# A change to a kernel

A Trainium2 kernel in raw Bass. Each change is traced through the code before it is run; then its result is given, and at the end why.

## The inputs

From the reference program:

~~~python
D_MODEL = 1024
BATCH = 1
SEQ = 512
DEPTH = 2
QBLK = 128
NORM_EPS = 1e-6
ROPE_BASE = 10000.0
MAX_POS_OFFSET = 4096
A_HEADS = 8
A_HEAD_DIM = 64
IDX_HEADS = 4
IDX_DIM = 64
DSA_TOPK = 256
A_WIDTH = A_HEADS * A_HEAD_DIM
B_HEADS = 4
B_QK_DIM = 64
B_V_DIM = 128
RET_CHUNK = 128
B_WIDTH = B_HEADS * B_V_DIM
C_HEADS = 4
C_QK_DIM = 64
C_V_DIM = 128
C_WIDTH = C_HEADS * C_V_DIM
D_HEADS = 8
D_NOPE_DIM = 64
D_ROPE_DIM = 32
D_V_DIM = 64
D_Q_LORA = 256
D_KV_LORA = 128
D_WIDTH = D_HEADS * D_V_DIM
EVEN_MIX_WIDTH = A_WIDTH + B_WIDTH
ODD_MIX_WIDTH = C_WIDTH + D_WIDTH
EVEN_WIDTHS = (A_WIDTH, A_WIDTH, A_WIDTH, A_WIDTH,
               IDX_HEADS * IDX_DIM, IDX_DIM, IDX_HEADS,
               B_HEADS * B_QK_DIM, B_HEADS * B_QK_DIM,
               B_WIDTH, B_WIDTH)
ODD_WIDTHS = (C_HEADS * 2 * C_QK_DIM, C_HEADS * 2 * C_QK_DIM,
              C_WIDTH, C_WIDTH,
              D_Q_LORA, D_KV_LORA, D_ROPE_DIM, D_WIDTH)
EVEN_IN = sum(EVEN_WIDTHS)
DEPTH_2 = 1
def setup_inputs(seed=0):
    out = dict(first_inputs(seed))
    for name, value in second_inputs(seed + 1).items():
        if name != "x":
            out[name + "_2"] = value
    return out
def setup_inputs(seed=0):
    import zlib
    import numpy as np
    out = dict(_drawn_inputs(seed))
    spreads = {}
    factors = {'diff_subln': 24.474,
     'mla_q_norm': 8.0,
     'mla_kv_norm': 8.0,
     'ffn1_norm_2': 4.303,
     'mix_norm_2': 2.78,
     'hgrn_lb_logits_2': 5.255,
     'hgrn_out_norm_2': 6.952,
     'gdn_out_norm_2': 5.898,
     'ffn2_norm_2': 4.919}
    for name, (base, spread) in spreads.items():
        noise = np.random.default_rng([zlib.crc32(name.encode()), seed]).standard_normal(out[name].shape)
        drawn = base * np.exp(spread * noise) if base else spread * noise
        out[name] = __import__('jax').numpy.asarray(drawn.astype(out[name].dtype))
    for name, factor in factors.items():
        out[name] = (out[name] * factor).astype(out[name].dtype)
    return out
~~~

## The kernel

This version passes the check below. Parts that the changes do not touch are left out, as marked.

~~~python
from contextlib import ExitStack
import numpy as np
import concourse.bass as bass
from concourse import mybir
F32 = mybir.dt.float32
I32 = mybir.dt.int32
ALU = mybir.AluOpType
ACT = mybir.ActivationFunctionType
AX = mybir.AxisListType
P = 128
T = 512
NT = T // P
D = 1024
KD = D // P
BANK = 512
BANKS = 8
ALL_BANKS = tuple(range(BANKS))
LOW_BANKS, HIGH_BANKS = (0, 1, 2, 3), (4, 5, 6, 7)
SIDE_BANKS = (4, 5)
WORK_BANKS = tuple(range(BANKS - 2))
# ... lines 21 to 74 left out
    at, n = {}, 0
    for k, v in out.items():
        at[k] = (n, n + v.shape[1])
# ... lines 78 to 82 left out
    at, n = {}, 0
    for k, c in GAIN_ROWS:
        at[k] = n
# ... lines 86 to 91 left out
        blk, at = [], 0
# ... lines 93 to 146 left out
class Program:
    def __init__(self, nc, ctx, A, out, stages):
# ... lines 149 to 159 left out
        self.conv_w = sb("conv_columns", [P, 4 * 32])
# ... lines 161 to 167 left out
        sem = lambda name: ctx.enter_context(nc.semaphore(name))
        self.sem = sem
# ... lines 170 to 197 left out
        self.steps = {"dve": sem("dve_step"), "act": sem("act_step"), }
        self.step_n = {"dve": 0, "act": 0}
        self.angles_reduced = sem("angles_reduced")
        self.branches_added = sem("branches_added")
        self.conv_done = sem("conv_done")
        self.conv_silu = sem("conv_silu")
# ... lines 204 to 244 left out
        self.decays_beta = sem("decays_beta")
# ... lines 246 to 254 stand in the diff
        self.output_deviations = sem("output_deviations")
# ... lines 256 to 268 left out
        self.banks_in_turn = ALL_BANKS
# ... lines 270 to 277 left out
    def const(self, name, n=None):
        a, b = self.const_at[name]
        return self.consts[:, a:b]
# ... lines 281 to 289 left out
    def next_bank(self, key, among=None):
        assert key not in self.jobs, key
        among = among or self.banks_in_turn
        at = self.pool_at.get(among, 0)
        self.pool_at[among] = at + 1
        bank = among[at % len(among)]
# ... lines 296 to 298 left out
    def bank(self, key):
        return self.psum[:, self.jobs[key][0], :]
# ... lines 301 to 304 left out
    def free_of(self, key):
        return self.bank_free[self.jobs[key][0]]
    def one_more(self, who):
        self.step_n[who] += 1
        return self.steps[who]
# ... lines 310 to 318 left out
def pe_transpose(K, pe, key, src, n_cols=P):
    bank = K.next_bank(key)
# ... lines 321 to 325 left out
def pe_token_major(K, pe, key, act, n_cols, k0=0, nk=KD, col=0, blk=None, started=False, tiles=range(NT)):
    slot = K.ring[:, blk % SLOTS]
    for t in tiles:
        bank = K.next_bank((key, t))
# ... lines 330 to 337 left out
def pe_feature_major(K, pe, key, act, cols, blk, started=False):
    slot = K.ring[:, blk % SLOTS]
    for n, c in enumerate(cols):
        bank = K.next_bank((key, n))
# ... lines 342 to 348 left out
def pe_square(K, pe, key, act, after=None):
# ... lines 350 to 353 left out
def pe_square_half(K, pe, key, act, blk, half, k0, nk, after=None):
    slot = K.ring[:, blk % SLOTS]
    for t in range(NT):
        bank = pe_fresh(K, pe, (key, half, t))
# ... lines 358 to 370 left out
def quarters(K, blk, nk, inner=None):
# ... lines 372 to 389 left out
def pe_seven(K, pe, key, blk, nk, act, weights, tokens, token_major, inner=None, late_tokens=False):
# ... lines 391 to 400 left out
        bank = pe_fresh(K, pe, (key, name))
# ... lines 402 to 416 left out
def dve_weight_sums(K, dve, blk, nk, weights, used, inner=None):
# ... lines 418 to 428 left out
def dve_token_sums(K, dve, act, nk, tokens, used=None, but_last=False):
# ... lines 430 to 446 left out
def dve_product(K, dve, key, name, out, other, op=ALU.add, scale=None, keep=False):
    key = (key, name)
    bank = K.bank(key)
    if len(out.shape) == 3:
        bank = pair(bank)
    dve.wait_ge(K.full_of(key), K.turn(key))
    if scale is None:
        ins = dve.tensor_tensor(out, other, bank, op)
    else:
        ins = dve.scalar_tensor_tensor(out, bank, scale, other, ALU.mult, ALU.add)
# ... lines 457 to 465 left out
def dve_seven_added(K, dve, key, quarter, copied, base, scale, between=None, finish=None):
# ... lines 467 to 489 left out
def dve_seven_fresh(K, dve, key, quarter, base, between=None):
# ... lines 491 to 501 left out
def mean_square(K, t, half=None):
# ... lines 503 to 525 left out
    key = ((s, "out"), half, t)
# ... lines 527 to 537 left out
    key = (s, "next", t, 0)
    act.wait_ge(K.full_of(key), K.turn(key))
    for c in range(4):
        ins = act.activation(K.h_t[:, c, t * P:(t + 1) * P], K.bank(key)[:, c * P:(c + 1) * P], ACT.Copy,
                             scale=K.gains[:, gain + c:gain + c + 1])
    ins.then_inc(K.free_of(key), 1)
def dve_next_evict(K, dve, s, t, gain):
    key = (s, "next", t, 1)
# ... lines 546 to 549 left out
def dve_shift(K, dve, at, t):
    dve.tensor_scalar(K.stat[:, at + 8 + t:at + 9 + t], K.stat[:, at + 2 * t:at + 2 * t + 1], EPS, None,
                      ALU.add).then_inc(K.means_shifted, 1)
# ... lines 553 to 558 left out
def dve_next_diagonal(K, dve, s, t):
# ... lines 560 to 562 left out
    dve.tensor_scalar(K.diag[:, t % 2, :], K.const("ident"), rate, None, ALU.mult).then_inc(K.diagonals, 1)
# ... lines 564 to 586 left out
def dve_residual_tail(K, dve, s, scale, following):
    for half in range(2):
        for t in range(NT):
# ... lines 590 to 592 left out
            dve.scalar_tensor_tensor(x, K.bank(key), scale, x, ALU.mult, ALU.add).then_inc(K.rows_added, 1)
# ... lines 594 to 606 left out
    name, at = NORM_GAINS[s]
# ... lines 608 to 619 left out
def sp_setup_rest(K, sp):
# ... lines 621 to 623 left out
    at = 0
    for name, n in (("diff_subln", 128), ("hgrn_out_norm_2", 128), ("gdn_out_norm_2", 128), ("gdn_a_log_2", 16),
                    ("gdn_dt_bias_2", 16)):
        sp.dma_start(K.small_rows[:, at:at + n], K.A[name][0:1, :].to_broadcast([P, n])).then_inc(K.consts_landed, 16)
        at += n
    lam = K.A["diff_lambda"].rearrange("a b c -> a (b c)")
    sp.dma_start(K.small_rows[:, at:at + 256], lam.to_broadcast([P, 256])).then_inc(K.consts_landed, 16)
CONST_DMAS = 2 + 6
def pe_setup(K, pe, s):
# ... lines 633 to 635 left out
    bank = K.next_bank("gains")
    n = GAIN_COUNT
    pe.transpose(bank[:, 0:n], stage[0:n, 0, :], K.const("ident")[0:n, 0:n])
    pe.transpose(bank[:, P:2 * P], stage[:, 1, :], K.const("ident")).then_inc(K.full_of("gains"), 1)
    after = pe_next_norm(K, pe, "setup")
# ... lines 641 to 675 left out
def dve_setup(K, dve, s):
    dve.memset(K.eps[:], EPS).then_inc(K.one_more("dve"), 1)
    dve.wait_ge(K.steps["dve"], K.step_n["dve"])
# ... lines 679 to 684 stand in the diff
            dve.wait_ge(K.full_of("gains"), K.turn("gains"))
# ... lines 686 to 688 left out
            dve.tensor_copy(K.conv_w[:], bank[:, P:2 * P]).then_inc(K.free_of("gains"), 1)
# ... lines 690 to 693 left out
def dve_angles(K, dve):
# ... lines 695 to 699 left out
    for t in range(NT):
        dve.tensor_scalar(ang[:, t, :], K.const("freq"), posf[:, t:t + 1], None, ALU.mult).then_inc(K.one_more("dve"), 1)
# ... lines 702 to 708 left out
    for n, quarter in ((0, 0.0), (1, 0.25)):
        dve.tensor_scalar(tmp[:, n, :], flat, 1.0 / two_pi, quarter, ALU.mult, ALU.add).then_inc(K.one_more("dve"), 1)
        dve.wait_ge(K.steps["dve"], K.step_n["dve"])
        dve.tensor_scalar(tmp[:, n, :], tmp[:, n, :], magic, None, ALU.add).then_inc(K.one_more("dve"), 1)
        dve.wait_ge(K.steps["dve"], K.step_n["dve"])
        dve.tensor_scalar(tmp[:, n, :], tmp[:, n, :], -magic, None, ALU.add).then_inc(K.one_more("dve"), 1)
        dve.wait_ge(K.steps["dve"], K.step_n["dve"])
        dve.scalar_tensor_tensor(red[:, n, :], tmp[:, n, :], -c1, flat, ALU.mult, ALU.add).then_inc(K.one_more("dve"), 1)
        dve.wait_ge(K.steps["dve"], K.step_n["dve"])
        dve.scalar_tensor_tensor(red[:, n, :], tmp[:, n, :], -c2, red[:, n, :], ALU.mult, ALU.add).then_inc(K.one_more("dve"), 1)
        dve.wait_ge(K.steps["dve"], K.step_n["dve"])
        dve.scalar_tensor_tensor(red[:, n, :], tmp[:, n, :], -c3, red[:, n, :], ALU.mult, ALU.add).then_inc(K.one_more("dve"), 1)
        dve.wait_ge(K.steps["dve"], K.step_n["dve"])
        dve.tensor_scalar(red[:, n, :], red[:, n, :], np.pi / 2 * n, 3.1415925, ALU.add, ALU.min).then_inc(K.one_more("dve"), 1)
        dve.wait_ge(K.steps["dve"], K.step_n["dve"])
        ins = dve.tensor_scalar(red[:, n, :], red[:, n, :], -3.1415925, None, ALU.max)
# ... lines 725 to 729 left out
    for n in range(2):
        a = K.small_rows[:, 416 + 128 * n:416 + 128 * n + 64]
        b = K.small_rows[:, 416 + 128 * n + 64:416 + 128 * (n + 1)]
        dve.tensor_tensor_reduce(out=tmp[:, 0, 0:64], in0=a, in1=b, scale=1.0, scalar=0.0,
                                                    op0=ALU.mult, op1=ALU.add, accum_out=K.lam[:, n:n + 1]).then_inc(K.one_more("dve"), 1)
        dve.wait_ge(K.steps["dve"], K.step_n["dve"])
    dve.tensor_copy(K.stat[:, 76:77], posf[:, 0:1]).then_inc(K.lambda_sums, 1)
def dve_lambda(K, dve):
# ... lines 738 to 740 left out
    dve.tensor_scalar(K.lam[:, 4:5], K.lam[:, 4:5], -LAM_INIT, None, ALU.add).then_inc(K.one_more("dve"), 1)
# ... lines 742 to 745 left out
    V = {}
# ... lines 747 to 758 left out
    V = ffn_views(K)
# ... lines 760 to 781 left out
def act_ffn(K, act, s):
    V = ffn_views(K)
# ... lines 784 to 786 left out
    for b in range(1, FFN_BLOCKS):
        gate = V["gates"][:, b % 2, 0:2 * T]
        key = ((s, b), "p1")
# ... lines 790 to 792 left out
        act.copy(V["copied"][:, 0, :], K.bank(key)).then_inc(K.free_of(key), 1)
# ... lines 794 to 796 left out
    before = ((s, FFN_BLOCKS - 1), "p2")
    for n in range(5):
        key = ((s, "out", n), "p1")
        act.wait_ge(K.full_of(key), K.turn(key))
        act.wait_ge(K.free_of(before), K.turn(before))
        act.activation(V["copied"][:, 0, :], K.bank(key), ACT.Copy, scale=0.5).then_inc(K.free_of(key), 1)
        before = ((s, "out", n), "p2")
# ... lines 804 to 826 left out
        key = ((s, "out"), 1, t)
# ... lines 828 to 841 left out
    V = ffn_views(K)
# ... lines 843 to 851 left out
        key = ((s, 0), 2 + n)
# ... lines 853 to 861 left out
        key = (s, b)
        both = V["gates"][:, b % 2, :].rearrange("p (q i t) -> p i q t", q=2, i=4)
# ... lines 864 to 885 left out
        key = (s, "out", n)
# ... lines 887 to 906 left out
    masked, at = K.carve(at, 2, T)
    probs, at = K.carve(at, 2, T)
    probs_t, at = K.carve(at, 2, T)
    return masked, probs, probs_t, at
def pe_attention(K, pe, tag, steps, bufs, beside=None):
# ... lines 912 to 944 left out
def act_attention(K, act, tag, steps, bufs, beside=None):
# ... lines 946 to 966 left out
def dve_attention(K, dve, tag, steps, bufs, beside=None):
# ... lines 968 to 996 left out
    key = (s, "mixed", kt)
# ... lines 998 to 1052 left out
    V, e = {}, 0
# ... lines 1054 to 1056 left out
        V[name], e = K.carve(e, *shape)
# ... lines 1058 to 1062 left out
        at = e
        V[name], e = K.carve(e, *shape)
# ... lines 1065 to 1071 left out
    steps = []
# ... lines 1073 to 1081 left out
EVEN_STREAMS = ("bqk", "bv", "ag", "bg")
# ... lines 1083 to 1086 left out
        key = (s, "index", i, h)
        bank = K.next_bank(key, HIGH_BANKS)
# ... lines 1089 to 1092 left out
def pe_even(K, pe, s):
    V = even_views(K)
    K.banks_in_turn = LOW_BANKS
# ... lines 1096 to 1117 left out
    K.banks_in_turn = LOW_BANKS
    fill = (None for name in EVEN_STREAMS for _ in pe_stream_token(K, pe, (s, name), K.h_t))
    def beside(m):
        pe_take(fill, 4)
        K.banks_in_turn = SIDE_BANKS
# ... lines 1123 to 1139 left out
        K.banks_in_turn = LOW_BANKS
    pe_attention(K, pe, "a", even_steps(K, V), V["att"], beside)
    K.banks_in_turn = ALL_BANKS
# ... lines 1143 to 1152 left out
    bank = pe_fresh(K, pe, (s, "u", t))
# ... lines 1154 to 1162 left out
        bank = pe_fresh(K, pe, (s, "qk", t, par))
# ... lines 1164 to 1172 left out
        bank = pe_fresh(K, pe, (s, "r", t, par))
# ... lines 1174 to 1182 left out
    V = even_views(K)
# ... lines 1184 to 1232 left out
    key = ((s, name), t)
# ... lines 1234 to 1250 left out
    V = even_views(K)
# ... lines 1252 to 1301 left out
        ins = dve.tensor_tensor(m, m, V["ag"][:, t, :], ALU.mult)
# ... lines 1303 to 1316 left out
        ins = dve.tensor_tensor(m, m, V["bg"][:, t, :], ALU.mult)
# ... lines 1318 to 1328 left out
    ins = dve.tensor_tensor(V["kz"][:, t, :].rearrange("p (h c) -> p h c", h=B_H),
                            k.rearrange("p (h c) -> p h c", h=B_H), over(K.const("zeta"), 64, 2), ALU.mult)
# ... lines 1331 to 1333 left out
    bank = K.bank((s, "u", t))
# ... lines 1335 to 1347 left out
        key = (s, "qk", t, par)
# ... lines 1349 to 1370 left out
    V, e = {}, 0
# ... lines 1372 to 1374 left out
        at = e
        V[name], e = K.carve(e, *shape)
# ... lines 1377 to 1380 left out
        at = e
        V[name], e = K.carve(e, *shape)
# ... lines 1383 to 1395 left out
    steps = []
# ... lines 1397 to 1407 left out
    steps = []
# ... lines 1409 to 1423 left out
def pe_odd(K, pe, s):
    V = odd_views(K)
# ... lines 1426 to 1445 left out
    K.banks_in_turn = LOW_BANKS
    fill = (None for name in ("cg", "dg") for _ in pe_stream_token(K, pe, (s, name), K.h_t))
# ... lines 1448 to 1466 left out
        K.banks_in_turn = SIDE_BANKS
# ... lines 1468 to 1478 left out
        K.banks_in_turn = LOW_BANKS
    heads_there(0)
    pe_attention(K, pe, "m", mla_steps(K, V), V["att"], beside_mla)
    K.banks_in_turn = ALL_BANKS
# ... lines 1483 to 1513 left out
    V = odd_views(K)
    for t in range(NT):
        key = ((s, "lat"), t)
# ... lines 1517 to 1526 left out
        key = ((s, name), "p1")
# ... lines 1528 to 1578 left out
    key = ((s, name), t)
# ... lines 1580 to 1585 left out
def act_latents_up(K, act, s, V):
    for t in range(NT):
        for n, (c0, c1) in enumerate(((0, 512), (512, 768))):
            key = (s, "uq", t, n)
            act.wait_ge(K.full_of(key), K.turn(key))
            act.copy(V["qd"][:, t, c0:c1], K.bank(key)[:, 0:c1 - c0]).then_inc(K.free_of(key), 1)
    for t in range(NT):
        for n in range(2):
# ... lines 1594 to 1598 left out
            act.copy(full, bank[:, :, 0:M_N]).then_inc(K.one_more("act"), 1)
            act.copy(values, bank[:, :, M_N:M_N + M_V]).then_inc(K.free_of(key), 1)
def dve_odd(K, dve, s):
    V = odd_views(K)
# ... lines 1603 to 1620 left out
    def beside_diff(n):
# ... lines 1622 to 1629 left out
        if n in range(8, 12):
# ... lines 1631 to 1636 left out
            dve.tensor_copy(full[:, :, M_N:M_Q], rope.to_broadcast([P, M_H, M_R])).then_inc(
# ... lines 1638 to 1644 left out
    def beside_mla(n):
        if n in range(2, 6):
            t = n - 2
            o1 = V["o1"][:, t, :]
            dve.scalar_tensor_tensor(o1, V["o2"][:, t, :], K.lam[:, 4:5], o1, ALU.mult, ALU.add).then_inc(
# ... lines 1650 to 1683 left out
    V = {}
# ... lines 1685 to 1713 left out
def gdn_views(K, V):
    e = 0
    for name, shape in (("c_qk", (2 * 4, T)), ("v_tok", (NT, 512)), ("k_tok", (NT, 256)), ("lower", (4 * NT, P)),
                        ("rr", (4 * NT, P)), ("tt", (4 * NT, 64)), ("qk", (4 * NT, P)), ("decay", (2, 512)),
                        ("masked", (2, 512)), ("cums", (2, 512)), ("z", (NT, 512)), ("pad", (2, T + 3)),
                        ("acc", (2, T)), ("c_v", (2, T)), ("sq", (2, T)), ("og_s", (4, T)), ("gd", (8, 64)),
                        ("norms", (3, 16))):
        V[name], e = K.carve(e, *shape)
    serial = e
    for name, shape in (("state_s", (4, P)), ("decayed", (4, P)), ("resid", (4, P)), ("v_new", (4, P)),
                        ("q_state", (4, P)), ("kte", (2 * 4, P))):
# ... lines 1725 to 1732 stand in the diff
    V["x6"], e = K.carve(e, 4 * NT, 64)
    V["sc16"] = K.sc16[:]
    V["gd_raw"] = K.gd_raw[:]
def halves(ap, m):
    return ap.rearrange("p (n r m) -> p n r m", r=2, m=m)
def pe_mix(K, pe, s):
    V = mix_views(K)
# ... lines 1740 to 1745 left out
    for g in range(2):
# ... lines 1747 to 1773 left out
        if g == 0:
            fill = pe_stream_feature(K, pe, (s, "hq", 1), K.h_t)
        else:
            fill = pe_stream_token(K, pe, (s, "gate_h", 0), K.h_t)
# ... lines 1778 to 1785 left out
        else:
            fill = pe_stream_token(K, pe, (s, "gate_h", 1), K.h_t)
            pe_take(fill, 2 * KD)
# ... lines 1789 to 1792 left out
    pe_take(fill, 2 * KD)
# ... lines 1794 to 1802 left out
    pe_token_major(K, pe, (s, "gab"), K.h_t, 32, blk=blk)
# ... lines 1804 to 1810 stand in the diff
    pe.wait_ge(K.outputs_reloaded, 16)
# ... lines 1812 to 1830 left out
    K.banks_in_turn = WORK_BANKS
    pe.wait_ge(K.hgrn_k_to_end, g + 1)
    for h in range(4):
        bank = pe_fresh(K, pe, (s, "ke", g, h))
# ... lines 1835 to 1852 left out
        bank = pe_fresh(K, pe, (s, "ho", g, j))
# ... lines 1854 to 1861 left out
    K.banks_in_turn = ALL_BANKS
# ... lines 1863 to 1867 left out
        bank = K.next_bank((key, n), FILL_BANKS)
# ... lines 1869 to 1882 left out
        bank = K.next_bank((key, t), FILL_BANKS)
# ... lines 1884 to 1892 left out
def pe_take(stream, n):
    for _ in range(n):
        next(stream, None)
def pe_fresh(K, pe, key):
    bank = K.next_bank(key)
    if K.turn(key) > 1:
# ... lines 1899 to 1912 stand in the diff
    pe_take(fill, NT * KD)
    pe_gdn_outputs(K, pe, s, V, 3)
# ... lines 1915 to 1921 stand in the diff
        yield from pe_stream_token(K, pe, (s, "gz", g), K.h_t)
# ... lines 1923 to 1930 left out
def pe_gdn_prepare(K, pe, s, V, g, fill):
    c_qk = V["c_qk"][:, 4 * (g % 2):4 * (g % 2) + 4, :]
    bank = pe_fresh(K, pe, (s, "sums", g))
    for n in range(4):
        pe.wait_ge(K.squared, 4 * g + n + 1)
        for j in range(NT):
            last = pe.matmul(bank[:, 4 * n + j:4 * n + j + 1], gdn_squares(V, n)[:, j * P:(j + 1) * P],
                             K.const("ones")[:, 0:1], start=True, stop=True)
# ... lines 1939 to 1941 left out
    for n in range(4):
        bank = pe_fresh(K, pe, (s, "scale", g, n))
        for j in range(NT):
            col = V["norms"][:, 2, 4 * n + j:4 * n + j + 1]
            last = pe.matmul(bank[:, j * P:(j + 1) * P], col.to_broadcast([P, P]), K.const("ident"), start=True, stop=True)
        last.then_inc(K.full_of((s, "scale", g, n)), 1)
    pe_take(fill, 2)
# ... lines 1949 to 1952 left out
    for pair in ((0, 1), (2, 3)):
        pe_gdn_decays(K, pe, s, V, g, pair)
        for j in pair:
            bank = pe_fresh(K, pe, (s, "kq", g, j))
            ts = slice(j * P, (j + 1) * P)
# ... lines 1958 to 1960 left out
            last.then_inc(K.full_of((s, "kq", g, j)), 1)
# ... lines 1962 to 1968 stand in the diff
def gdn_squares(V, n):
    return V["sq" if n < 2 else "c_v"][:, n % 2, :]
def pe_gdn_values(K, pe, s, V, g, n):
    pe.wait_ge(K.conv_silu, 8 * g + 5 + n)
    pe_transpose(K, pe, (s, "v_tok", g, n), lambda t: V["c_v"][:, n % 2, t * P:(t + 1) * P])
def pe_gdn_decays(K, pe, s, V, g, tiles):
    for j in tiles:
        pe.wait_ge(K.cum_scaled, NT * g + j + 1)
        bank = pe_fresh(K, pe, (s, "diff", g, j))
        pe.matmul(bank, K.const("after"), V["cums"][:, j % 2, :], start=True, stop=True).then_inc(K.full_of((s, "diff", g, j)), 1)
def pe_gdn_inverse_and_state(K, pe, s, V, g, fill):
    lower, rr, tt, x5, x6 = V["lower"], V["rr"], V["tt"], V["x5"], V["x6"]
    units = range(4 * NT)
    pe.wait_ge(K.blocks_solved, 2 * g + 1)
    for p in range(2):
        bank = pe_fresh(K, pe, (s, "x5", g, p))
        a, b = slice(64 * p, 64 * p + 32), slice(64 * p + 32, 64 * p + 64)
# ... lines 1986 to 1992 stand in the diff
        pe.wait_ge(K.free_of((s, "x5", g, p)), K.turn((s, "x5", g, p)))
    b = slice(32, 64)
    bank = pe_fresh(K, pe, (s, "t5", g))
    for u in units:
        last = pe.matmul(bank[b, 32 * u:32 * u + 32], V["block_t"][b, u, :], x5[b, u, :], start=True, stop=True)
    last.then_inc(K.full_of((s, "t5", g)), 1)
    for p in range(2):
        a, b = slice(64 * p, 64 * p + 32), slice(64 * p + 32, 64 * p + 64)
        bank = pe_fresh(K, pe, (s, "r5", g, p))
# ... lines 2002 to 2008 stand in the diff
    for p in range(2):
        bank = pe_fresh(K, pe, (s, "x6", g, p))
        for u in units[8 * p:8 * p + 8]:
# ... lines 2012 to 2017 stand in the diff
    for p in range(2):
        pe.wait_ge(K.free_of((s, "x6", g, p)), K.turn((s, "x6", g, p)))
        bank = pe_fresh(K, pe, (s, "r6", g, p))
        for u in units[8 * p:8 * p + 8]:
# ... lines 2022 to 2027 stand in the diff
        pe.wait_ge(K.free_of((s, "r5", g, p)), K.turn((s, "r5", g, p)))
# ... lines 2029 to 2032 left out
    for j in range(NT):
        n = NT * g + j
        ts = slice(j * P, (j + 1) * P)
# ... lines 2036 to 2048 left out
        bank = pe_fresh(K, pe, (s, "vn", g, j))
# ... lines 2050 to 2068 left out
        bank = pe_fresh(K, pe, (s, "do", g, j))
# ... lines 2070 to 2075 left out
def act_mix(K, act, s):
    V = mix_views(K)
    act.wait_ge(K.lb_shifted, 1)
    act.activation(V["lb"][:, 2:4, :], V["lb"][:, 0:2, :], ACT.Exp).then_inc(K.lb_exps, 1)
    for g in range(2):
# ... lines 2081 to 2087 left out
        if g == 0:
# ... lines 2089 to 2093 left out
            act.copy(K.stat[:, 72:73], K.stat[:, 73:74]).then_inc(K.hgrn_queries, 1)
# ... lines 2095 to 2097 left out
        for lv in range(LEVELS + 2):
# ... lines 2099 to 2102 left out
            for t in HGRN_TILES_AFTER[lv]:
                if t < NT:
                    act.wait_ge(K.full_of(((s, "hi", g), t)), K.turn(((s, "hi", g), t)))
                    act.copy(V["v"][:, t, :], K.bank(((s, "hi", g), t))).then_inc(K.free_of(((s, "hi", g), t)), 1)
# ... lines 2107 to 2118 left out
        for h in range(4):
            act.wait_ge(K.full_of((s, "ke", g, h)), K.turn((s, "ke", g, h)))
            act.copy(V["k"][:, h, :], K.bank((s, "ke", g, h))).then_inc(K.free_of((s, "ke", g, h)), 1)
        if g == 0:
            act.wait_ge(K.hgrn_queries_used, 1)
            for h in range(4):
                act.wait_ge(K.full_of(((s, "hq", 1), h)), K.turn(((s, "hq", 1), h)))
                act.copy(V["q"][:, h, :], K.bank(((s, "hq", 1), h))).then_inc(K.free_of(((s, "hq", 1), h)), 1)
        else:
            act_gate(K, act, V["gate_y"], (s, "gate_h", 0), 0)
        for j in range(NT):
            dst = V["o"][:, j, g * 512:(g + 1) * 512]
            act.wait_ge(K.full_of((s, "ho", g, j)), K.turn((s, "ho", g, j)))
            act.activation(dst, K.bank((s, "ho", g, j)), ACT.Copy, scale=DK ** -0.5).then_inc(K.free_of((s, "ho", g, j)), 1)
# ... lines 2133 to 2142 left out
    for kt in range(KD):
        act.wait_ge(K.full_of((s, "o_t", kt)), K.turn((s, "o_t", kt)))
        act.copy(V["o_t"][:, kt, :], K.bank((s, "o_t", kt))).then_inc(K.free_of((s, "o_t", kt)), 1)
        act.wait_ge(K.free_of((s, "o_t", kt)), K.turn((s, "o_t", kt)))
    act_gate(K, act, V["gate_y"], (s, "gate_h", 1), 1, (2, 3))
    for half in range(2):
        key = ((s, "y_h", half), "p1")
        act.wait_ge(K.full_of(key), K.turn(key))
        act.copy(V["y"][:, 0:2, half * BANK:half * BANK + HALF], pair(K.bank(key))).then_inc(K.free_of(key), 1)
    for t in range(NT):
        raw = V["gd_raw"][:, t, :]
        act.wait_ge(K.full_of(((s, "gab"), t)), K.turn(((s, "gab"), t)))
        act.copy(raw, K.bank(((s, "gab"), t))[:, 0:32]).then_inc(K.free_of(((s, "gab"), t)), 1)
# ... lines 2156 to 2167 left out
    for n in range(4):
        key = ((s, "y_g", n), "p1")
        act.wait_ge(K.full_of(key), K.turn(key))
        if n < 2:
            act.copy(V["y2"][:, 0:2, n * BANK:n * BANK + HALF], pair(K.bank(key))).then_inc(K.free_of(key), 1)
        else:
# ... lines 2174 to 2176 left out
            act.copy(V["copied2"], K.bank(key)).then_inc(K.free_of(key), 1)
    for kt in range(KD):
# ... lines 2179 to 2181 left out
        act.copy(K.h_t[:, kt, :], K.bank((s, "y_t", kt))).then_inc(K.free_of((s, "y_t", kt)), 1)
# ... lines 2183 to 2185 left out
def act_gate(K, act, dst, key, half, tiles=range(NT)):
# ... lines 2187 to 2189 left out
def act_gdn(K, act, s, V):
# ... lines 2191 to 2203 stand in the diff
    for t in range(NT):
# ... lines 2205 to 2211 left out
def act_gdn_following(K, act, s, V, g, tile):
    if g < 3:
        act_gdn_pad(K, act, s, V, g + 1, tile)
    else:
        act_gdn_gate(K, act, s, V, tile)
def act_gdn_pad(K, act, s, V, g, n):
    key = ((s, "gqk", g), n) if n < 4 else ((s, "gv", g), n - 4)
    c = 8 * g + n
# ... lines 2220 to 2226 stand in the diff
        dst = V["c_qk"][:, 4 * (g % 2) + n, :]
    else:
        dst = V["c_v"][:, n % 2, :]
        if n < 6:
            act.wait_ge(K.full_of((s, "sums", g)), K.turn((s, "sums", g)))
        else:
            act.wait_ge(K.full_of((s, "v_tok", g, n - 6)), K.turn((s, "v_tok", g, n - 6)))
    act.activation(dst, V["acc"][:, n % 2, :], ACT.Silu).then_inc(K.conv_silu, 1)
def act_gdn_square(K, act, s, V, g, n):
    act.wait_ge(K.conv_silu, 8 * g + n + 1)
    if g and n < 2:
        act.wait_ge(K.full_of((s, "sums", g - 1)), K.turn((s, "sums", g - 1)))
    if g and n >= 2:
        act.wait_ge(K.full_of((s, "v_tok", g - 1, n)), K.turn((s, "v_tok", g - 1, n)))
    act.activation(gdn_squares(V, n), V["c_qk"][:, 4 * (g % 2) + n, :], ACT.Square).then_inc(K.squared, 1)
# ... lines 2242 to 2255 left out
def act_gdn_prepare(K, act, s, V, g):
# ... lines 2257 to 2264 left out
    act_gdn_pad(K, act, s, V, g, 5)
    act_gdn_decay(K, act, s, V, g, 2)
    act_gdn_decay(K, act, s, V, g, 3)
    for m in range(2):
        act.wait_ge(K.full_of((s, "k_tok", g, m)), K.turn((s, "k_tok", g, m)))
        src = K.bank((s, "k_tok", g, m)).rearrange("p (t c) -> p t c", t=NT)
        act.copy(V["k_tok"][:, :, m * P:(m + 1) * P], src).then_inc(K.free_of((s, "k_tok", g, m)), 1)
    act_gdn_conv_silu(K, act, s, V, g, 4)
    act_gdn_pad(K, act, s, V, g, 6)
    act_gdn_conv_silu(K, act, s, V, g, 5)
    act_gdn_pad(K, act, s, V, g, 7)
    act_gdn_values(K, act, s, V, g, 0)
    act_gdn_values(K, act, s, V, g, 1)
    act.wait_ge(K.outputs_gated, g)
# ... lines 2279 to 2286 stand in the diff
    act.copy(V["v_tok"][:, :, n * P:(n + 1) * P], src).then_inc(K.free_of((s, "v_tok", g, n)), 1)
def act_gdn_inverse_and_state(K, act, s, V, g):
# ... lines 2289 to 2295 stand in the diff
                   scale=-1.0).then_inc(K.free_of(key), 1)
    key = (s, "r5", g, 0)
# ... lines 2298 to 2312 stand in the diff
        col = j * 16 + 4 * g
        if j:
# ... lines 2315 to 2318 left out
            for v in range(4):
                ins = act.activation(V["q_state"][:, v, :], K.bank(key)[:, v * P:(v + 1) * P], ACT.Copy,
# ... lines 2321 to 2325 left out
        act.copy(V["v_new"].rearrange("p v t -> p (v t)"), K.bank(key)).then_inc(K.free_of(key), 1)
# ... lines 2327 to 2362 left out
def dve_mix(K, dve, s):
# ... lines 2364 to 2371 left out
    dve.tensor_tensor(lb[:, 4, :], lb[:, 2, :], lb[:, 3, :], ALU.add).then_inc(K.one_more("dve"), 1)
# ... lines 2373 to 2378 left out
    for g in range(2):
# ... lines 2380 to 2390 left out
        for h in range(4):
            dve.tensor_tensor_scan(V["b"][:, h, :], K.const("scan"), V["w"][:, 0, h * T:(h + 1) * T],
                                                 0.0, ALU.mult, ALU.add).then_inc(K.one_more("dve"), 1)
# ... lines 2394 to 2418 left out
        for lv in range(LEVELS):
# ... lines 2420 to 2422 left out
            dve.tensor_tensor(wh[:, :, 1, :], wh[:, :, 1, :], halves(q, m)[:, :, 1, :], ALU.mult).then_inc(K.one_more("dve"), 1)
            dve.wait_ge(K.steps["dve"], K.step_n["dve"])
            dve.tensor_tensor(wh[:, :, 0, :], wh[:, :, 0, :], halves(k, m)[:, :, 0, :], ALU.mult).then_inc(K.hgrn_factors, 1)
# ... lines 2426 to 2437 left out
        dve.tensor_tensor(V["w"][:, 1, :].rearrange("p (c i) -> p c i", i=CH),
                                 ends[:, :, CH - 1:CH].to_broadcast([P, 4 * NC, CH]), ends, ALU.subtract).then_inc(K.hgrn_to_end, 1)
# ... lines 2440 to 2487 left out
    dve.tensor_tensor(g4(1), raw[:, :, 0:16], over(K.small_rows[:, 400:416], NT), ALU.add).then_inc(K.softplus_in, 1)
    dve.wait_ge(K.softplus_exp, 1)
    dve.tensor_scalar(gd[:, 3, :], gd[:, 3, :], 1.0, None, ALU.add).then_inc(K.softplus_one, 1)
    dve.wait_ge(K.softplus_ln, 1)
    dve.scalar_tensor_tensor(gd[:, 3, :], gd[:, 1, :], 0.0, gd[:, 3, :], ALU.max, ALU.add).then_inc(K.one_more("dve"), 1)
# ... lines 2493 to 2514 left out
    for half in range(2):
        quarter = lambda c, t: V["y2"][:, 2 * t:2 * t + 2, half * BANK + c * HALF:half * BANK + (c + 1) * HALF]
        def finish(c, t):
# ... lines 2518 to 2525 left out
            dve.tensor_tensor(y, y, y_h, ALU.add).then_inc(K.branches_added, 1)
# ... lines 2527 to 2530 left out
def dve_head_norm(K, dve, o, col, gain, gate, squares, n_squares, done):
# ... lines 2532 to 2541 left out
    for t in range(NT):
# ... lines 2543 to 2546 left out
        else:
            ins.then_inc(K.one_more("dve"), 1)
# ... lines 2549 to 2563 stand in the diff
        dve_gdn_prepare(K, dve, s, V, g)
        dve_gdn_inverse_and_state(K, dve, s, V, g)
# ... lines 2566 to 2584 stand in the diff
    elif g:
        dve.wait_ge(K.full_of((s, "diff", g - 1, j + 2)), K.turn((s, "diff", g - 1, j + 2)))
    col = j * 16 + 4 * g
    rates = V["gd"][:, 0, col:col + 4].unsqueeze(2).to_broadcast([P, 4, P])
    dve.tensor_tensor(V["cums"][:, j % 2, :].rearrange("p (v t) -> p v t", v=4), over(K.const("cum"), 4), rates,
# ... lines 2590 to 2600 left out
def dve_gdn_products(K, dve, s, V, g, j):
    col = j * 16 + 4 * g
    beta = V["gd"][:, 2, col:col + 4].unsqueeze(2).to_broadcast([P, 4, P])
# ... lines 2604 to 2609 left out
    dve.tensor_tensor(V["masked"][:, j % 2, :].rearrange("p (m w) -> p m w", m=2),
                      K.bank(key).rearrange("p (m w) -> p m w", m=2), over(K.const("pair"), 2), ALU.mult).then_inc(K.free_of(key), 1)
    dve.wait_ge(K.steps["dve"], K.step_n["dve"])
    dve.wait_ge(K.free_of(key), K.turn(key))
    two = lambda w: masked[:, :, w, :].unsqueeze(2).to_broadcast([P, 2, 2, P])
    by_head = lambda ap: ap.rearrange("p (m r) t -> p m r t", r=2)
# ... lines 2616 to 2622 stand in the diff
    dve_gdn_cums(K, dve, s, V, g, 0)
# ... lines 2624 to 2638 left out
        dve_gdn_products(K, dve, s, V, g, j)
# ... lines 2640 to 2650 stand in the diff
        rows, cols = 31 - j, min(j + 1, 16)
        column = bm[:, 32 * j + j + 1:32 * j + 32].unsqueeze(2).to_broadcast([P, rows, cols])
        row = over(bt[:, 16 * j:16 * j + cols], rows)
        outer = V["bx"][:, 0:rows * cols].rearrange("p (i c) -> p i c", c=cols)
        rest = bt[:, 16 * (j + 1):512].rearrange("p (i c) -> p i c", c=16)[:, :, 0:cols]
# ... lines 2656 to 2658 left out
        dve.wait_ge(K.steps["dve"], K.step_n["dve"])
# ... lines 2660 to 2675 stand in the diff
    key = (s, "r6", g, 1)
    dve.wait_ge(K.full_of(key), K.turn(key))
    dve.tensor_scalar(V["rr"][0:64, 8:16, 64:128], K.bank(key)[0:64, :].rearrange("p (u c) -> p u c", c=64), -1.0, None,
                      ALU.mult).then_inc(K.free_of(key), 1)
    state, decayed = V["state_s"], V["decayed"]
    for j in range(NT):
        col = j * 16 + 4 * g
        if j:
            key = (s, "ks", g, j)
            dve.wait_ge(K.full_of(key), K.turn(key))
            for v in range(4):
                ins = dve.scalar_tensor_tensor(V["resid"][:, v, :], K.bank(key)[:, v * P:(v + 1) * P],
                                               V["gd"][:, 7, col + v:col + v + 1], V["v_tok"][:, j, v * P:(v + 1) * P],
                                               ALU.mult, ALU.add)
# ... lines 2690 to 2698 left out
        if j < NT - 1:
# ... lines 2700 to 2702 left out
            if j:
                dve.wait_ge(K.steps["dve"], K.step_n["dve"])
                dve.tensor_tensor(state, decayed, bank, ALU.add).then_inc(K.free_of(key), 1)
# ... lines 2706 to 2711 left out
def dve_gdn_output(K, dve, s, V, g, j):
# ... lines 2713 to 2715 left out
    if j:
        dve.wait_ge(K.free_of((s, "qs", g, j)), K.turn((s, "qs", g, j)))
        dve.tensor_tensor(o, V["q_state"].rearrange("p v t -> p (v t)"), K.bank(key), ALU.add).then_inc(K.free_of(key), 1)
# ... lines 2719 to 2725 stand in the diff
            pool.dma_start(K.og_dram[:, 4 * (g - 1):4 * g, :], V["og_s"]).then_inc(K.outputs_spilled, 16)
        pool.memset(V["bt"], 0.0).then_inc(K.identity_set, 1)
        pool.wait_ge(K.identity_set, 3 * g + 1)
# ... lines 2729 to 2734 stand in the diff
            pool.tensor_copy(V["tt"][rows, :, rows], V["block"][rows]).then_inc(K.blocks_placed, 1)
        pool.wait_ge(K.blocks_solved, 2 * g + 2)
        for b in (2, 3, 0, 1):
            rows = slice(32 * b, 32 * b + 32)
            pool.tensor_copy(V["rr"][rows, :, rows], V["block_t"][rows]).then_inc(K.blocks_placed, 1)
# ... lines 2740 to 2752 left out
ROW_OF = {"even": ("post_norm", 0), "odd": ("post_norm", 1)}
def build(nc, A, out, stages=STAGES):
    with ExitStack() as ctx:
# ... lines 2756 to 2759 left out
        K.halves = ctx.enter_context(nc.sbuf_tensor("block_halves", [P, 2], F32))
# ... lines 2761 to 2814 left out
        def _(pool):
            rows = [ROW_OF[s] for s in stages if s in ROW_OF] + [("final_norm_2", None)]
            for n, (name, i) in enumerate(rows):
# ... lines 2818 to 2828 left out
                pool.dma_start(K.row[:], src.to_broadcast([P, D])).then_inc(K.row_landed, 16)
# ... lines 2830 to 2847 left out
~~~

## The check

Each version is built for the chip and then run in the instruction-level simulator with its race detector on. The run must end, and the outputs must be finite and agree with the reference within bounds. A version can fail by a data race, a semaphore race, a deadlock, NaN or inf, wrong values, a read of memory that it has not written, or a refusal by the build. The simulator fills memory that was never written with NaN and refuses most reads of bytes that still belong to an earlier tile. The race detector takes semaphore waits and drains, with what follows from them, as order. Queue order serves between TensorE's matmuls and transposes, except in the row-tile case below; on another engine it does not order a compute instruction's write after an earlier compute instruction's read, whatever the distance. It also counts as data races, when nothing orders them, two engines on one PSUM bank and 32-partition quadrant, reads included; two matmuls from different row tiles of one tiling mode into one bank and quadrant; and two Pool instructions in which different Q7 cores both read or both write the same 16 partitions, the cores being counted from each operand's start partition. A wait on an engine's compute instruction covers its earlier compute instructions. Most reads of SBUF or PSUM bytes last written under another tensor's name are refused, padding included.

## Change 1, to the kernel above

~~~diff
--- before.py
+++ after.py
@@ -246,9 +246,12 @@
         self.decays_used = sem("decays_used")
         self.products_ready = sem("products_ready")
         self.identity_set = sem("identity_set")
+        self.lower_ready = sem("lower_ready")
+        self.blocks_gathered = sem("blocks_gathered")
         self.blocks_solved = sem("blocks_solved")
         self.blocks_placed = sem("blocks_placed")
         self.triangles_zeroed = sem("triangles_zeroed")
+        self.delta_entered = sem("delta_entered")
         self.residual_ready = sem("residual_ready")
         self.keys_to_end = sem("keys_to_end")
         self.output_squares = sem("output_squares")
@@ -679,6 +682,7 @@
     dve.memset(K.stat[:], 0.0).then_inc(K.stat_zeroed, 1)
     dve.wait_ge(K.stat_zeroed, 1)
     dve.wait_ge(K.ident_landed, 16)
+    dve.tensor_reduce(K.halves[:], K.const("ident").rearrange("p (q h c) -> p h q c", q=4, h=2), AX.XY, ALU.add).then_inc(K.one_more("dve"), 1)
     for t in range(NT):
         dve_next_diagonal(K, dve, "setup", t)
         if t == 1:
@@ -1725,8 +1729,9 @@
         V[name], e = K.carve(e, *shape)
     assert e <= K.ARENA, e
     e = serial
-    for name, n in (("bm", 1024), ("bt", 512), ("bx", 256)):
+    for name, n in (("bm", 1024), ("bt", 512), ("bx", 256), ("diag", 512)):
         V[name], e = K.carve(e, n)
+    V["diag"] = V["diag"].rearrange("p (u c) -> p u c", c=32)
     V["block"], V["block_t"] = (V["bm"][:, 512 * n:512 * n + 512].rearrange("p (u c) -> p u c", c=32) for n in range(2))
     V["o_tok"], _ = K.carve(4096 + 2048 + 1024, NT, 512)
     V["x5"], e = K.carve(4096 + 2048 + 1024 + 2048 + 2048 + 1024 + 2048, 4 * NT, 32)
@@ -1804,7 +1809,7 @@
     pe.drain().then_inc(K.phase_met, 1)
     blk = K.next_block()
     pe.wait_ge(K.weight_landed[blk % SLOTS], K.landed_at[blk])
-    K.banks_in_turn = HIGH_BANKS
+    K.banks_in_turn = LOW_BANKS
     pe_feature_major(K, pe, (s, "gqk", 0), K.h_t, [0, P, 2 * P, 3 * P], blk)
     pe.wait_ge(K.phase_met, K.phase_end("pe"))
     pe_gdn(K, pe, s, V)
@@ -1899,14 +1904,15 @@
         pe.wait_ge(K.free_of(key), K.turn(key) - 1)
     return bank
 def pe_gdn(K, pe, s, V):
-    K.banks_in_turn = WORK_BANKS
+    K.banks_in_turn = SIDE_BANKS
     pe.wait_ge(K.gdn_decays, 1)
     bank = pe_fresh(K, pe, (s, "gam"))
+    K.banks_in_turn = WORK_BANKS
     pe.matmul(bank[:, 0:64], K.const("cum"), V["gd"][:, 0, :], start=True, stop=True)
     pe.matmul(bank[:, 64:128], K.const("ones"), V["gd"][:, 0, :], start=True, stop=True)
     pe.matmul(bank[:, 128:192], K.const("after"), V["gd"][:, 0, :], start=True, stop=True).then_inc(K.full_of((s, "gam")), 1)
     fill = pe_gdn_stream(K, pe, s)
-    pe_take(fill, LEAD)
+    pe_take(fill, FIRST_LEAD)
     for g in range(4):
         pe_gdn_prepare(K, pe, s, V, g, fill)
         pe_gdn_inverse_and_state(K, pe, s, V, g, fill)
@@ -1915,7 +1921,7 @@
     for n in range(4):
         pe.wait_ge(K.free_of((s, "og_t", 3, n)), K.turn((s, "og_t", 3, n)))
     K.banks_in_turn = ALL_BANKS
-LEAD = 12
+LEAD, FIRST_LEAD = 12, 16
 def pe_gdn_stream(K, pe, s):
     for g in range(4):
         yield from pe_stream_feature(K, pe, (s, "gv", g), K.h_t)
@@ -1962,7 +1968,7 @@
         pe_take(fill, 4)
     for m in range(2):
         pe_transpose(K, pe, (s, "k_tok", g, m), lambda t, m=m: c_qk[:, 2 + m, t * P:(t + 1) * P])
-    pe_take(fill, 4 * KD - LEAD - 14)
+    pe_take(fill, 4 * KD - (LEAD if g else FIRST_LEAD) - 14)
     for n in range(2):
         pe_gdn_values(K, pe, s, V, g, n)
     pe_take(fill, 4 * KD)
@@ -1986,7 +1992,6 @@
         for u in units:
             last = pe.matmul(bank[b, 32 * u:32 * u + 32], lower[a, u, b], V["block"][a, u, :], start=True, stop=True)
         last.then_inc(K.full_of((s, "x5", g, p)), 1)
-    pe_gdn_values(K, pe, s, V, g, 2)
     pe_take(fill, 4)
     pe.wait_ge(K.blocks_solved, 2 * g + 2)
     for p in range(2):
@@ -2002,7 +2007,6 @@
         for u in units:
             last = pe.matmul(bank[a, 32 * u:32 * u + 32], x5[b, u, :], V["block_t"][b, u, :], start=True, stop=True)
         last.then_inc(K.full_of((s, "r5", g, p)), 1)
-    pe_gdn_values(K, pe, s, V, g, 3)
     pe_take(fill, 4)
     pe.wait_ge(K.blocks_placed, 6 * g + 2)
     pe.wait_ge(K.free_of((s, "t5", g)), K.turn((s, "t5", g)))
@@ -2012,6 +2016,7 @@
             last = pe.matmul(bank[64:128, 64 * (u % 8):64 * (u % 8) + 64], lower[0:64, u, 64:128], tt[0:64, u, :],
                              start=True, stop=True)
         last.then_inc(K.full_of((s, "x6", g, p)), 1)
+    pe_gdn_values(K, pe, s, V, g, 2)
     pe_take(fill, 4)
     pe.wait_ge(K.free_of((s, "r5", g, 1)), K.turn((s, "r5", g, 1)))
     pe.wait_ge(K.blocks_placed, 6 * g + 4)
@@ -2022,6 +2027,7 @@
             last = pe.matmul(bank[0:64, 64 * (u % 8):64 * (u % 8) + 64], x6[64:128, u, :], rr[64:128, u, 64:128],
                              start=True, stop=True)
         last.then_inc(K.full_of((s, "r6", g, p)), 1)
+    pe_gdn_values(K, pe, s, V, g, 3)
     pe_take(fill, 4)
     pe.wait_ge(K.blocks_placed, 6 * g + 6)
     for p in range(2):
@@ -2191,13 +2197,12 @@
     bank = K.bank((s, "gam"))
     act.wait_ge(K.full_of((s, "gam")), K.turn((s, "gam")))
     act.activation(V["gd"][:, 4:7, :].rearrange("p a b -> p (a b)"), bank[:, 0:192], ACT.Exp).then_inc(K.free_of((s, "gam")), 1)
-    for n in range(4):
-        act_gdn_pad(K, act, s, V, 0, n)
+    for n in range(5):
+        if n < 4:
+            act_gdn_pad(K, act, s, V, 0, n)
         if n:
             act_gdn_conv_silu(K, act, s, V, 0, n - 1)
-    act_gdn_conv_silu(K, act, s, V, 0, 3)
-    for n in range(4):
-        act_gdn_square(K, act, s, V, 0, n)
+            act_gdn_square(K, act, s, V, 0, n - 1)
     for g in range(4):
         act_gdn_prepare(K, act, s, V, g)
         act_gdn_inverse_and_state(K, act, s, V, g)
@@ -2220,7 +2225,13 @@
     act.wait_ge(K.full_of(key), K.turn(key))
     if c >= 2:
         act.wait_ge(K.conv_done, c - 1)
-    act.copy(V["pad"][:, n % 2, 3:T + 3], K.bank(key)).then_inc(K.free_of(key), 1)
+    act.copy(V["pad"][:, n % 2, 3:T + 3], K.bank(key)).then_inc(K.one_more("act"), 1)
+    if c >= 2:
+        act.wait_ge(K.conv_silu, c - 1)
+    act.activation(V["acc"][:, n % 2, :], K.bank(key), ACT.Copy, scale=conv_tap(K, g, n, 3)).then_inc(K.free_of(key), 1)
+def conv_tap(K, g, n, i):
+    tile = (2 * g + n, 8 + 2 * g + n - 2)[n >= 2] if n < 4 else 16 + 4 * g + n - 4
+    return K.conv_w[:, 32 * i + tile:32 * i + tile + 1]
 def act_gdn_conv_silu(K, act, s, V, g, n):
     act.wait_ge(K.conv_done, 8 * g + n + 1)
     if n < 4:
@@ -2279,8 +2290,6 @@
     for n in range(4):
         act.wait_ge(K.full_of(((s, "gz", g), n)), K.turn(((s, "gz", g), n)))
         act.activation(V["z"][:, n, :], K.bank(((s, "gz", g), n)), ACT.Silu).then_inc(K.free_of(((s, "gz", g), n)), 1)
-    act_gdn_conv_silu(K, act, s, V, g, 6)
-    act_gdn_conv_silu(K, act, s, V, g, 7)
 def act_gdn_values(K, act, s, V, g, n):
     act.wait_ge(K.full_of((s, "v_tok", g, n)), K.turn((s, "v_tok", g, n)))
     src = K.bank((s, "v_tok", g, n)).rearrange("p (t c) -> p t c", t=NT)
@@ -2289,7 +2298,6 @@
     key = (s, "x5", g, 0)
     act.wait_ge(K.full_of(key), K.turn(key))
     act.copy(V["x5"][32:64].rearrange("p u c -> p (u c)"), K.bank(key)[32:64, :]).then_inc(K.free_of(key), 1)
-    act_gdn_values(K, act, s, V, g, 2)
     key = (s, "t5", g)
     act.wait_ge(K.full_of(key), K.turn(key))
     act.activation(V["tt"][32:64, :, 0:32], K.bank(key)[32:64, :].rearrange("p (u c) -> p u c", c=32), ACT.Copy,
@@ -2298,15 +2306,18 @@
     act.wait_ge(K.full_of(key), K.turn(key))
     act.activation(V["rr"][0:32, :, 32:64], K.bank(key)[0:32, :].rearrange("p (u c) -> p u c", c=32), ACT.Copy,
                    scale=-1.0).then_inc(K.free_of(key), 1)
-    act_gdn_values(K, act, s, V, g, 3)
+    act_gdn_conv_silu(K, act, s, V, g, 6)
     key = (s, "x6", g, 0)
     act.wait_ge(K.full_of(key), K.turn(key))
     act.copy(V["x6"][64:128, 0:8, :].rearrange("p u c -> p (u c)"), K.bank(key)[64:128, :]).then_inc(K.free_of(key), 1)
+    act_gdn_conv_silu(K, act, s, V, g, 7)
+    act_gdn_values(K, act, s, V, g, 2)
     act_gdn_following(K, act, s, V, g, 0)
     key = (s, "r6", g, 0)
     act.wait_ge(K.full_of(key), K.turn(key))
     act.activation(V["rr"][0:64, 0:8, 64:128], K.bank(key)[0:64, :].rearrange("p (u c) -> p u c", c=64), ACT.Copy,
                    scale=-1.0).then_inc(K.free_of(key), 1)
+    act_gdn_values(K, act, s, V, g, 3)
     act_gdn_keys_to_end(K, act, s, V, g, 0)
     act_gdn_following(K, act, s, V, g, 1)
     for j in range(NT):
@@ -2549,15 +2560,11 @@
             dve.wait_ge(K.steps["dve"], K.step_n["dve"])
 def dve_gdn(K, dve, s, V):
     gd = V["gd"]
+    dve.memset(V["pad"][:, :, 0:3], 0.0).then_inc(K.delta_entered, 1)
     dve.wait_ge(K.free_of((s, "gam")), K.turn((s, "gam")))
     dve.tensor_scalar(gd[:, 7, :], gd[:, 4, :], -1.0, None, ALU.mult).then_inc(K.one_more("dve"), 1)
     dve.tensor_tensor(gd[:, 6, :], gd[:, 6, :], gd[:, 2, :], ALU.mult).then_inc(K.one_more("dve"), 1)
-    dve.memset(V["pad"][:, :, 0:3], 0.0).then_inc(K.one_more("dve"), 1)
-    dve.memset(V["rr"], 0.0).then_inc(K.one_more("dve"), 1)
-    dve.tensor_reduce(K.halves[:], K.const("ident").rearrange("p (q h c) -> p h q c", q=4, h=2), AX.XY, ALU.add).then_inc(K.one_more("dve"), 1)
-    dve.wait_ge(K.steps["dve"], K.step_n["dve"])
-    dve.memset(V["tt"], 0.0).then_inc(K.triangles_zeroed, 1)
-    dve.wait_ge(K.steps["dve"], K.step_n["dve"])
+    dve.wait_ge(K.delta_entered, 1)
     for n in range(4):
         dve_gdn_conv(K, dve, s, V, 0, n)
     for g in range(4):
@@ -2566,19 +2573,12 @@
     dve_gdn_outputs(K, dve, s, V, 3)
 def dve_gdn_conv(K, dve, s, V, g, n):
     key = ((s, "gqk", g), n) if n < 4 else ((s, "gv", g), n - 4)
-    c = 8 * g + n
     dve.wait_ge(K.free_of(key), K.turn(key))
-    if c >= 2:
-        dve.wait_ge(K.conv_silu, c - 1)
-    tile = (2 * g + n, 8 + 2 * g + n - 2)[n >= 2] if n < 4 else 16 + 4 * g + n - 4
     acc, x = V["acc"][:, n % 2, :], V["pad"][:, n % 2, :]
-    w = lambda i: K.conv_w[:, 32 * i + tile:32 * i + tile + 1]
-    dve.tensor_scalar(acc, x[:, 0:T], w(0), None, ALU.mult).then_inc(K.one_more("dve"), 1)
-    dve.wait_ge(K.steps["dve"], K.step_n["dve"])
-    for i in range(1, 3):
-        dve.scalar_tensor_tensor(acc, x[:, i:T + i], w(i), acc, ALU.mult, ALU.add).then_inc(K.one_more("dve"), 1)
+    for i in range(2):
+        dve.scalar_tensor_tensor(acc, x[:, i:T + i], conv_tap(K, g, n, i), acc, ALU.mult, ALU.add).then_inc(K.one_more("dve"), 1)
         dve.wait_ge(K.steps["dve"], K.step_n["dve"])
-    dve.scalar_tensor_tensor(acc, x[:, 3:T + 3], w(3), acc, ALU.mult, ALU.add).then_inc(K.conv_done, 1)
+    dve.scalar_tensor_tensor(acc, x[:, 2:T + 2], conv_tap(K, g, n, 2), acc, ALU.mult, ALU.add).then_inc(K.conv_done, 1)
 def dve_gdn_cums(K, dve, s, V, g, j):
     if j >= 2:
         dve.wait_ge(K.full_of((s, "diff", g, j - 2)), K.turn((s, "diff", g, j - 2)))
@@ -2616,7 +2616,7 @@
     if j == 0 and g:
         dve.wait_ge(K.full_of((s, "og_t", g - 1, 3)), K.turn((s, "og_t", g - 1, 3)))
     ins = dve.tensor_tensor(by_head(V["lower"][:, 4 * j:4 * j + 4, :]), two(0), by_head(decay), ALU.mult)
-    ins.then_inc(K.one_more("dve"), 1)
+    ins.then_inc(K.lower_ready, 1)
     ins = dve.tensor_tensor(by_head(V["qk"][:, 4 * j:4 * j + 4, :]), two(1), by_head(decay), ALU.mult)
     ins.then_inc(K.products_ready if j == NT - 1 else K.decays_used, 1)
 def dve_gdn_prepare(K, dve, s, V, g):
@@ -2640,11 +2640,9 @@
     dve_gdn_conv(K, dve, s, V, g, 4)
     dve_gdn_conv(K, dve, s, V, g, 5)
     bm, bt = V["bm"], V["bt"]
-    dve.wait_ge(K.steps["dve"], K.step_n["dve"])
-    for b in range(4):
-        rows = slice(32 * b, 32 * b + 32)
-        units = V["lower"][rows, :, rows].rearrange("p u c -> p c u").unsqueeze(2).to_broadcast([32, 32, 2, 4 * NT])
-        dve.transpose(bm[rows, :].rearrange("p (i c) -> p c i", c=32), units).then_inc(K.one_more("dve"), 1)
+    dve.wait_ge(K.blocks_gathered, 16 * (g + 1))
+    units = V["diag"].rearrange("p u c -> p c u").unsqueeze(2).to_broadcast([P, 32, 2, 4 * NT])
+    dve.transpose(bm.rearrange("p (i c) -> p c i", c=32), units).then_inc(K.one_more("dve"), 1)
     dve.wait_ge(K.steps["dve"], K.step_n["dve"])
     dve.wait_ge(K.identity_set, 3 * (g + 1))
     for j in range(31):
@@ -2660,16 +2658,16 @@
     dve.transpose(V["block"].rearrange("p u (h c) -> p c h u", h=2), bt.rearrange("p (i c) -> p c i", c=16)).then_inc(K.blocks_solved, 1)
     dve.wait_ge(K.blocks_solved, 2 * g + 1)
     dve.transpose(V["block_t"], V["block"]).then_inc(K.blocks_solved, 1)
-    dve_gdn_conv(K, dve, s, V, g, 6)
-    dve_gdn_conv(K, dve, s, V, g, 7)
 def dve_gdn_inverse_and_state(K, dve, s, V, g):
     key = (s, "x5", g, 1)
     dve.wait_ge(K.full_of(key), K.turn(key))
     dve.tensor_copy(V["x5"][96:128].rearrange("p u c -> p (u c)"), K.bank(key)[96:128, :]).then_inc(K.free_of(key), 1)
+    dve_gdn_conv(K, dve, s, V, g, 6)
     key = (s, "r5", g, 1)
     dve.wait_ge(K.full_of(key), K.turn(key))
     dve.tensor_scalar(V["rr"][64:96, :, 96:128], K.bank(key)[64:96, :].rearrange("p (u c) -> p u c", c=32), -1.0, None,
                       ALU.mult).then_inc(K.free_of(key), 1)
+    dve_gdn_conv(K, dve, s, V, g, 7)
     key = (s, "x6", g, 1)
     dve.wait_ge(K.full_of(key), K.turn(key))
     dve.tensor_copy(V["x6"][64:128, 8:16, :].rearrange("p u c -> p (u c)"), K.bank(key)[64:128, :]).then_inc(K.free_of(key), 1)
@@ -2719,7 +2717,10 @@
     else:
         dve.tensor_copy(o, K.bank(key)).then_inc(K.free_of(key), 1)
 def pool_gdn(K, pool, V):
-    pool.wait_ge(K.triangles_zeroed, 1)
+    pool.wait_ge(K.delta_entered, 1)
+    pool.memset(V["rr"], 0.0).then_inc(K.triangles_zeroed, 1)
+    pool.memset(V["tt"], 0.0).then_inc(K.triangles_zeroed, 1)
+    pool.wait_ge(K.triangles_zeroed, 2)
     for g in range(4):
         if g:
             pool.wait_ge(K.free_of(("mix", "og_t", g - 1, 3)), K.turn(("mix", "og_t", g - 1, 3)))
@@ -2729,6 +2730,12 @@
         for h in range(2):
             ones = K.halves[:, h:h + 1].to_broadcast([P, 16])
             pool.tensor_copy(V["bt"][:, 256 * h:256 * (h + 1):17], ones).then_inc(K.identity_set, 1)
+        pool.wait_ge(K.identity_set, 3 * (g + 1))
+        for j in range(NT):
+            pool.wait_ge(K.lower_ready, NT * g + j + 1)
+            for b in range(4):
+                rows, units = slice(32 * b, 32 * b + 32), slice(4 * j, 4 * j + 4)
+                pool.tensor_copy(V["diag"][rows, units, :], V["lower"][rows, units, rows]).then_inc(K.blocks_gathered, 1)
         pool.wait_ge(K.blocks_solved, 2 * g + 1)
         for b in range(2):
             rows = slice(32 * b, 32 * b + 32)
~~~

### Trace

1. The diff, hunk by hunk.
   - Semaphores `lower_ready`, `blocks_gathered` and `delta_entered` are added.
   - The `K.halves` reduce moves to `dve_setup`.
   - `V["diag"]` (512 columns) is carved after `bx`.
   - `gqk 0` moves from banks 4-7 to 0-3, and `gam` moves to `SIDE_BANKS`.
   - The first fill lead becomes 16, with the later take adjusted.
   - `pe_gdn_values` 2 and 3 move behind the `x6` and `r6` matmuls.
   - The ACT start loop interleaves pad, silu and square.
   - ACT writes tap 3 into `acc`, and DVE adds taps 0 to 2.
   - ACT silu 6 and 7 move into the inverse phase, and values 2 and 3 move later in it.
   - The `rr` and `tt` memsets move to Pool, and the `pad` memset moves earlier.
   - The `lower` product increments `lower_ready`.
   - One 128-partition transpose of `diag` replaces four of `lower`.
   - DVE convs 6 and 7 move after the `x5` and `r5` evictions.
   - Pool gathers `diag`.

2. `K.halves`. The reduce follows `dve.wait_ge(K.ident_landed, 16)`, and it is the same instruction as before. Its Pool reader comes after `pool.wait_ge(K.delta_entered, 1)`. That increment belongs to a later DVE memset, and a wait covers the engine's earlier instructions. The tensor has its own name, `block_halves`. This closes.

3. Carve of `diag`. Relative to `serial`: `bm` 0-1024, `bt` 1024-1536, `bx` 1536-1792, `diag` 1792-2304. The other family places `state_s` 0-512, `decayed` 512-1024, `resid` 1024-1536, `v_new` 1536-2048, `q_state` 2048-2560 and `kte` 2560-3584. It reaches further than 2304, so `assert e <= K.ARENA` already covers the space. `diag` shares bytes with `v_new` and `q_state`.
   Can Pool write `diag` of group g while group g-1 still reads those? Pool first waits for `free_of(("mix","og_t",g-1,3))`. That transpose consumes the normed outputs, which follow the `do` matmul (the last reader of `v_new`) and `dve_gdn_output` (the reader of `q_state`). In the other direction, ACT writes `v_new` and `q_state` only in the state loop, behind PE work that waited for `blocks_solved`. DVE raises that after its `diag` transpose. Both directions are ordered.

4. Gather counts. `lower_ready` rises once per product: group 0 gives 1..4 and group 3 gives 13..16. Pool waits for `NT * g + j + 1`, which is 1 at first, 7 at g=1, j=2, and 16 last. Pool makes 4 copies per j, 16 per group, and DVE waits for `16 * (g + 1)`: 16, 32, 48, 64. Each copy reads `lower[rows, 4j:4j+4, rows]`, a [32,4,32] block, and writes the same shape into `diag`. All 128 partitions and 16 units are filled. Both operands are in SBUF, so Pool may take them.
   `diag` is rewritten at g+1 after Pool has waited for `blocks_solved, 2 * g + 1`, which follows the transpose.

5. Pool cores. A copy starting at partition 32 counts as cores 0 and 1 on partitions 32-63, while a whole-width Pool instruction uses cores 2 and 3 there. Does a whole-width one stand next to a gather? `pool.wait_ge(K.identity_set, 3 * (g + 1))` is between the `bt` copies and the first gather. Among the gathers, each b always has the same core assignment. After them comes the `blocks_solved` wait, which follows `blocks_gathered`. The full `rr` and `tt` memsets are followed by `triangles_zeroed, 2`, ahead of the placements. No pair is left.

6. The transpose. Input `p c u` with a repeat of 2 gives 32 x 2 x 16 = 1024 elements, and the output `p c i` also has 1024. The Trainium skill's vector page says that DVE transposes 32x32 blocks independently, so one 128-partition call gives what the four gave. `block_t` is already produced at full width. Values are unchanged.

7. Removed step increment on `lower`. PE reads `lower` for `x5` only after `blocks_solved`, which follows `blocks_gathered`, which follows `lower_ready`. In the products, `dve.wait_ge(K.steps["dve"], ...)` after the `masked` write waits for a step increment from left-out lines. The last printed `cums` or product increments are also partly out of sight. At product 2 the `masked[0]` rewrite needs product 0's reads to be finished. A step increment raised by any instruction after product 0 and waited for in product 1 covers them. The exact line is left out, and the printed part shows no lost cover.

8. Pool zeroing. Is the arena free when Pool writes `rr` and `tt`? The gate is DVE's first instruction in `dve_gdn`, now ahead of the `gam` wait. DVE has by then written `gd` (softplus and decays), itself an arena view of this family, so no new kind of entry is created. DVE's own phase wait is left out. Later writers of `rr` and `tt` on the other engines (ACT after `t5`, `r5` and `r6`, DVE after `r5` and `r6`) stand behind `blocks_solved`, which follows DVE's `identity_set` wait. Pool raises that after its zeroing wait. Ordered.

9. `acc` and `pad`. For c>=2 ACT waits `conv_done, c - 1`, so conv c-2 no longer uses either half. It then waits `conv_silu, c - 1`, so silu c-2 has read `acc`. The second activation raises `free_of`, which DVE awaits, and that covers the copy too. DVE adds x[0:T]·w0, x[1:]·w1 and x[2:]·w2, with step waits between; ACT gave x[3:]·w3. The sum is complete. The first three `pad` columns are guarded by `dve.wait_ge(K.delta_entered, 1)`. The missing step wait after `gd[7]` and `gd[6]` is made up by the first conv's step wait, before any reader.

10. Can ACT block itself on `conv_silu`? Start loop: pad 2 needs 1 and silu 0 was issued at n=1; pad 3 needs 2 and silu 1 was issued. Prepare: pad 5 needs silu 3, issued at n=4; pad 6 needs silus through 4, and `act_gdn_conv_silu(..., 4)` is just above; pad 7 needs through 5, also above. Following tile 0 has c=8g+8 and needs 8g+7, which is silu 6; tile 1 needs silu 7; both precede. For tiles 2 and 3 of the next group, silus 0 and 1 must stand before the pads. Those lines are left out, so this remains a residual risk.

11. Inverse phase.
   - DVE: x5,1 evict, conv 6, r5,1 evict, conv 7, x6,1 evict.
   - ACT: x5,0, t5, r5,0, silu 6, x6,0, silu 7, values 2, pad, r6,0, values 3.
   - PE: x5, t5, r5, x6, values 2, r6, values 3.

   Silu 6 needs conv 6, whose gate in this phase is only x5,1, and silu 7 needs conv 7, gated by r5,1. PE's values 2 waits `conv_silu` 8g+7, which ACT can meet without values 2. `r6` needs the x6 frees, and ACT's x6,0 eviction precedes its values-2 wait. Values 3 needs silu 7, already ahead. No cycle. In `c_v[0]`, silu 6 waits for `v_tok` 0, and the next group's square 2 waits for `v_tok` 2.

12. Bank turns. Over the six work banks the eleven jobs are x5_0, x5_1, t5, r5_0, r5_1, x6_0, x6_1, v2, r6_0, r6_1, v3. v2 reuses x5_1's bank, r6_0 t5's, r6_1 r5_0's and v3 r5_1's. Each earlier holder is evicted before the PE needs it. `gam` and `gqk` now sit on disjoint banks, and ACT frees all of them in the start code.

13. First lead. Sixteen takes are two whole `gv` tiles in the two fill banks. 16 + 14 + 2 = 32, as 12 + 14 + 6 was. The third tile now starts at the first take inside prepare and needs ACT's pad 4. The fourth starts at take 25 and needs pad 5, which stands before `act_gdn_decay(..., 2)`. Pad 4's exact place is left out, so the third tile's safety is not fully shown. Squares 0-3 of group 0 depend on nothing after `sums`, which speaks for it.

14. Weighing. No printed line gives a certain fault. The riskiest new access is Pool's `diag` write over `v_new` and `q_state`, closed by the `og_t` free wait and `blocks_solved`. What remains is a deadlock through unseen ACT order (pads 2 and 3 of the next group, or pad 4 against the longer lead). The forecast is that the version passes.

Verdict before the run: it passes the check (chance of passing: 77 in 100).

### Result

The version passed the check. It also gave the right result on a Trainium2 chip.

## Why change 1 passed

A near version failed with a data race:

~~~text
RaceCondition: Serialization hazard (Pool instruction with Q7 core 2 reading SBUF partitions 32-47 then Pool instruction with Q7 core 0 reading SBUF partitions 32-47): the earlier instruction is Pool instruction #12 and engine Pool is only synchronized with Pool instructions through #10 when the current instruction issues; two Q7 cores both reading, or both writing, the same 16 SBUF partitions at the same time can corrupt data and hang the Pool engine (seen on trn2 hardware). Make the Pool engine wait for the earlier instruction's completion before it issues the current one.
Earlier instruction:
[cut]
~~~

From that version to this one:

~~~diff
--- before.py
+++ after.py
@@ -2731,4 +2731,5 @@
             ones = K.halves[:, h:h + 1].to_broadcast([P, 16])
             pool.tensor_copy(V["bt"][:, 256 * h:256 * (h + 1):17], ones).then_inc(K.identity_set, 1)
+        pool.wait_ge(K.identity_set, 3 * (g + 1))
         for j in range(NT):
             pool.wait_ge(K.lower_ready, NT * g + j + 1)
~~~

The easiest place to break is Pool's step from full-width to 32-partition work. The two copies `pool.tensor_copy(V["bt"][:, 256 * h:256 * (h + 1):17], ones)` start at partition 0, so core 2 serves partitions 32-47. The gather `pool.tensor_copy(V["diag"][rows, units, :], V["lower"][rows, units, rows])` with b=1 starts at 32, so core 0 serves them.

`pool.wait_ge(K.identity_set, 3 * (g + 1))` keeps these apart: the memset and two copies raise the semaphore by 3 per group. `lower_ready` comes from DVE's products, ahead of DVE's own wait for this group's `identity_set`, and orders none of this group's `bt` copies.

The near version lacked only that wait. Its message reports core 2 then core 0 reading 32-47, with Pool synchronized through #10 and #12 open. It names no operands. Likely #10 is the `bt` memset, covered by `pool.wait_ge(K.identity_set, 3 * g + 1)`, #12 is the second identity copy, and the later instruction is the gather with b=1.

The deciding rule, two Q7 cores both reading, or both writing, the same 16 partitions when Pool has not waited for the earlier instruction's completion, comes from the message. The Trainium skill's GPSIMD page adds that consecutive Pool instructions are no barrier between cores. Later pairs among a group's own gathers and placements need nothing more: every gather keeps its block's cores, and the placements follow the `blocks_solved` wait.

The trace in hindsight. The forecast was right. Step 5 decided it: it named both core assignments and quoted the wait the near version lacked. 

Step 7 left a doubt that a printed line closes: `dve.wait_ge(K.free_of(key), K.turn(key))` follows the `masked` write of product 1, so it covers product 0's reads.

Step 8 rested on DVE's phase wait, step 10 on the order of silus 0 and 1 against the next group's pads 2 and 3, and step 13 on pad 4's place; all stand in left-out lines. The passing run met no deadlock there and no race over the zeroing. The separate chip run gave the right result.

To carry over. When narrow Pool instructions with nonzero start partitions are added after full-width ones, check that Pool waits for the last full-width instruction's completion, by its own count or that of a later Pool compute instruction, or drains; a wait on another engine's semaphore serves only if that increment follows it.
